# A change to a kernel

A Trainium2 kernel in raw Bass. Each change is traced through the code before it is run; then its result is given, and at the end why.

## The inputs

From the reference program:

~~~python
D_MODEL = 1024
BATCH = 1
SEQ = 256
DEPTH = 2
N_A_LAYERS = DEPTH // 2
N_B_LAYERS = DEPTH - N_A_LAYERS
EPS = 1e-6
NEG_INF = -1e30
GDN_QK_HEADS = 8
GDN_V_HEADS = 16
GDN_HEAD_DIM = 128
GDN_QK_DIM = GDN_QK_HEADS * GDN_HEAD_DIM
GDN_V_DIM = GDN_V_HEADS * GDN_HEAD_DIM
GDN_CONV_DIM = 2 * GDN_QK_DIM + GDN_V_DIM
GDN_IN_DIM = GDN_CONV_DIM + GDN_V_DIM + 2 * GDN_V_HEADS
GDN_CONV_WIDTH = 4
GDN_CHUNK = 64
SWA_Q_HEADS = 16
SWA_KV_HEADS = 4
SWA_GROUP = SWA_Q_HEADS // SWA_KV_HEADS
SWA_HEAD_DIM = 64
SWA_WINDOW = 128
SWA_BLOCK = 128
REL_BUCKETS = 32
REL_MAX_DISTANCE = 128
D_FF = 2816
FFN_CONV_WIDTH = 3
DEPTH_2 = 1
CHUNK = 64
Q_BLOCK = 128
GLA_HEADS = 4
GLA_DK = 128
GLA_DV = 256
GLA_LOWRANK = 16
GLA_GATE_TEMP = 16.0
MLA_HEADS = 8
MLA_Q_LORA = 384
MLA_KV_LORA = 256
MLA_NOPE = 128
MLA_ROPE = 64
MLA_V = 128
ROPE_THETA = 10000.0
D_FF_2 = ((8 * D_MODEL // 3 + 255) // 256) * 256
NORM_EPS = 1e-6
D_IN = sum(IN_SPLITS)
GLA_WIDTH = GLA_HEADS * GLA_DV
def setup_inputs(seed=0):
    out = dict(first_inputs(seed))
    for name, value in second_inputs(seed + 1).items():
        if name != "x":
            out[name + "_2"] = value
    return out
def setup_inputs(seed=0):
    import zlib
    import numpy as np
    out = dict(_drawn_inputs(seed))
    spreads = {}
    factors = {'kv_norm_w': 6.245,
     'b_norm_w': 8.0,
     'b_sinks': 15.092,
     'gla_norm_2': 27.816,
     'q_norm_2': 8.0,
     'kv_norm_2': 8.0,
     'b_gate_2': 8.0,
     'post_mix_norm_2': 3.307,
     'pre_ffn_norm_2': 3.408,
     'post_ffn_norm_2': 49.477,
     'b_a2_2': 3.87}
    for name, (base, spread) in spreads.items():
        noise = np.random.default_rng([zlib.crc32(name.encode()), seed]).standard_normal(out[name].shape)
        drawn = base * np.exp(spread * noise) if base else spread * noise
        out[name] = jnp.asarray(drawn.astype(out[name].dtype))
    for name, factor in factors.items():
        out[name] = (out[name] * factor).astype(out[name].dtype)
    return out
~~~

## The kernel

This version passes the check below. Parts that the changes do not touch are left out, as marked.

~~~python
from contextlib import ExitStack
import numpy as np
import concourse.bass as bass
from concourse import mybir
F32 = mybir.dt.float32
F32R = mybir.dt.float32r
I32 = mybir.dt.int32
ALU = mybir.AluOpType
ACT = mybir.ActivationFunctionType
AX = mybir.AxisListType
P = 128
SEQ, NT = 256, 2
D, KD = 1024, 8
UNIT = 1024
RING = 6
EPS = 1e-6
BIG = 1e30
VH = 16
QKH = 8
HD = 128
# ... lines 21 to 23 left out
GH, GDV = 4, 256
MH = 8
QL, KVL = 384, 256
# ... lines 27 to 31 left out
BASE, _n = {}, 0
for _name, _count in PLAN:
    BASE[_name] = _n
    _n += _count
UNITS = _n
COLS = [("a_norm", 8), ("ffn0_norm", 8), ("kv_norm", 8), ("b_norm", 8), ("ffn1_norm", 8),
# ... lines 38 to 40 left out
COL, _n = {}, 0
for _name, _count in COLS:
    COL[_name] = _n
    _n += _count
NCOLS = _n
# ... lines 46 to 52 left out
class Named(dict):
    def __getattr__(self, name):
        return self[name]
def unit(k, i=0):
    return Named(u=k + RING * i, q=k // RING + i, s=k % RING,
                           first=isinstance(i, int) and k + RING * i < RING)
def build(nc, x, stream, cols, tabs, rows, w_a2, rel_table, positions, out, band_scratch):
    with ExitStack() as ctx:
        def sb(name, shape, dt=F32):
            return ctx.enter_context(nc.sbuf_tensor(name, shape, dt))
        def sem(name):
            return ctx.enter_context(nc.semaphore(name))
        def sems(stage, names):
            return Named(**{n: sem(f"{stage}_{n}") for n in names.split()})
        raw = sb("raw", [P, RING, UNIT])
        whi = sb("whi", [P, RING, UNIT], F32R)
        wlo = sb("wlo", [P, RING, UNIT], F32R)
        xhi = sb("xhi", [P, 16, SEQ], F32R)
        xlo = sb("xlo", [P, 16, SEQ], F32R)
        fhi = sb("fhi", [P, 2, SEQ], F32R)
        flo = sb("flo", [P, 2, SEQ], F32R)
        resid = sb("resid", [P, NT, D])
        scr = sb("scr", [P, NT, D])
        col = sb("col", [P, NCOLS])
        tab = sb("tab", [P, NTABS])
# ... lines 78 to 84 stand in the diff
            n = int(np.prod(shape))
            assert offset + n <= AREA, (offset, n)
            v = area[:, offset:offset + n]
            if len(shape) == 2:
                v = v.rearrange("p (a b) -> p a b", a=shape[0])
            if len(shape) == 3:
                v = v.rearrange("p (a b c) -> p a b c", a=shape[0], b=shape[1])
            return v, offset + n
        ps = [ctx.enter_context(nc.psum_tensor(f"bank{b}", [P, 512], F32)) for b in range(8)]
        def tabv(name):
            n = dict(TABS)[name]
            return tab[:, TAB[name]:TAB[name] + n]
# ... lines 97 to 99 left out
        ident, ones, tri = tabv("ident"), tabv("ones"), tabv("tri")
        landed = [sem(f"landed{s}") for s in range(RING)]
        hi_ready, lo_ready, unit_done = sem("hi_ready"), sem("lo_ready"), sem("unit_done")
# ... lines 103 to 121 left out
        def three(out_ap, a_hi, a_lo, b_hi, b_lo, start, stop):
# ... lines 123 to 149 stand in the diff
            def link(ins):
                n[0] += 1
                ins.then_inc(s, 1)
                eng.wait_ge(s, n[0])
            return link
# ... lines 155 to 167 stand in the diff
                 "gla": [("gla_norm", 0)], "mla": [(None, 8)], "mixed": [(None, 0)],
                 "ffn2": [("pre_ffn", 0)]}
        TR = sems("turn", "ready turned hi lo")
# ... lines 171 to 189 stand in the diff
                for name, slot in TURNS[key]:
# ... lines 191 to 193 left out
        def turn_dve(dve, key):
            for pair in range(4):
                n = len(TURNS[key])
                dve.wait_ge(TR.hi, TB[key].split + 2 * n * (pair + 1))
                for name, slot in TURNS[key]:
                    for k in (2 * pair, 2 * pair + 1):
                        dve.scalar_tensor_tensor(
                            xlo[:, slot + k, :], ps[4 + pair][:, k % 2 * SEQ:k % 2 * SEQ + SEQ],
                            weight_of(name, k), xhi[:, slot + k, :].bitcast(F32), ALU.mult,
                            ALU.subtract).then_inc(TR.lo, 1)
# ... lines 204 to 231 stand in the diff
        ffn_a, _o = carve(_o, 2, SEQ)
        ACC = [[ps[0][:], ps[1][:]], [ps[2][:], ps[3][:]]]
        def ffn_unit(f, j, i, what):
            b = BASE[f"ffn{f}"]
            if what == "down":
                return unit(b + 3 * j + 4 if j < NF - 1 else b + 3 * NF - 1, i)
            half = 0 if what == "gate" else 1
            return unit(b + half if j == 0 else b + 3 * j - 1 + half, i)
        def ffn_pe(pe, f, conv):
            s = FS[f]
            bank_free, per_tile = (s.conv, 2) if conv else (s.act, 1)
            def up(j, i, reused):
# ... lines 244 to 256 stand in the diff
            with pe.Fori(0, (NF - 2) // 2) as i:
# ... lines 258 to 337 left out
        CV = sems("qkv", "first tap conv silu square turned copied_v copied_k")
        GT = sems("gate", "copied ba exp absx logs g beta cum cum_copied")
        QK, _o = carve(0, 16, SEQ)
        V, _o = carve(_o, NT, VH * HD)
        _groups = _o
        cy, _o = carve(_groups, 2, SEQ)
        csq, _o = carve(_o, P)
        cvt, _o = carve(_o, 2, SEQ)
        cba, _o = carve(_o, SEQ)
        bufs = []
        _o = _groups
        for m in range(2):
            bufs.append([])
            for t in range(NT):
# ... lines 352 to 357 left out
# ... lines 358 to 367 stand in the diff
            refill(act, BASE["ba"])
            act.wait_ge(GT.ba, 1)
# ... lines 370 to 378 left out
        def gates_dve(dve):
# ... lines 380 to 389 left out
            dve.scalar_tensor_tensor(gs(G), gs(G), -1.0,
# ... lines 391 to 398 stand in the diff
            mm.then_inc(GT.ba, 1)
            for b in range(32 + 2):
# ... lines 401 to 410 left out
# ... lines 411 to 425 stand in the diff
                act.wait_ge(CV.conv, b + 1)
# ... lines 427 to 433 left out
            def sum_squares(b):
                act.wait_ge(CV.turned, b + 1)
                for t in range(NT):
# ... lines 437 to 443 stand in the diff
                if b >= 2:
                    act.wait_ge(CV.silu, b - 1)
# ... lines 446 to 453 left out
        def qkv_dve(dve):
# ... lines 455 to 461 stand in the diff
                for tap in (1, 2, 3):
                    ins = dve.scalar_tensor_tensor(y[:, tap:SEQ], src[:, 0:SEQ - tap],
# ... lines 464 to 468 left out
                if b == 9:
                    dve.wait_ge(GT.cum, 1)
                    dve_link(dve.tensor_copy(gsc[:, GC * 32:GC * 32 + 32], ps[7][:, 0:32]))
                    dve.tensor_tensor(gsc[:, DEC * 32:DEC * 32 + 32], ps[7][:, 32:64],
                                      gsc[:, GC * 32:GC * 32 + 32], ALU.subtract).then_inc(GT.cum_copied, 1)
# ... lines 474 to 485 stand in the diff
        def by_head(i, t, g):
            c = i * 32 + t * 16 + 4 * g
            return gsc[:, c:c + 4].unsqueeze(2).broadcast_to([P, 4, P])
        def scalar(i, t, h):
            c = i * 32 + t * 16 + h
            return gsc[:, c:c + 1]
        def heads(bank, n=P):
# ... lines 493 to 495 left out
        def flat(buf):
            return buf.rearrange("p h c -> p (h c)")
        def group_cols(x, t, g):
            return x[:, t, g * 512:g * 512 + 512].rearrange("p (h c) -> p h c", h=4)
        def slot_of(k):
            return (k + 8) % 16
        def delta_pe(pe):
# ... lines 503 to 508 left out
            for p in range(2):
                if p:
                    pe.wait_ge(DN.o, 4 * p)
                for m, t in BOTH:
                    g, tok = 2 * p + m, slice(t * P, t * P + P)
                    for kq in range(2):
                        k, q = QK[:, 2 * g + kq, tok], QK[:, 8 + 2 * g + kq, tok]
# ... lines 516 to 523 stand in the diff
                        b = bufs[m][t]
                        if lv == 0:
                            pe.wait_ge(DN.init, 4 * p + i + 1)
# ... lines 527 to 536 left out
                    for i, (m, t) in enumerate(BOTH):
# ... lines 538 to 543 left out
                        mm.then_inc(DN.tpm, 1)
                for i in range(4):
                    pe.wait_ge(DN.updated, (p * LEVELS + LEVELS - 1) * 4 + i + 1)
# ... lines 547 to 555 stand in the diff
                    g = 2 * p + m
                    pe.wait_ge(DN.vn1, g + 1)
# ... lines 558 to 620 left out
        def delta_act(act):
# ... lines 622 to 631 stand in the diff
                for n in range(4 * LEVELS):
                    m, t = BOTH[n % 4]
                    act.wait_ge(DN.flipped, 4 * LEVELS * p + n + 1)
# ... lines 635 to 648 left out
            def split(pair):
                if pair == 4:
                    act.wait_ge(unit_done, BASE["wout"])
                act.wait_ge(DN.turned, pair + 1)
                s = slot_of(2 * pair)
                act.activation(xhi[:, s:s + 2, :].rearrange("p a b -> p (a b)"),
                               ps[4 + pair % 4][:], ACT.Copy, scale=colv("out_norm")).then_inc(DN.hi, 1)
# ... lines 656 to 673 left out
        def delta_dve(dve):
            dve.wait_ge(IN.tabs, 16)
            for m, t in BOTH:
# ... lines 677 to 683 stand in the diff
                return gs(i).rearrange("p t (h r) -> p t h r", r=2)
            def shared(i, q=0):
                return gs(i)[:, :, 8 * q:8 * q + 8].unsqueeze(3).broadcast_to([P, NT, 8, 2])
# ... lines 687 to 707 stand in the diff
                    for h in range(4):
                        hh, c = 4 * g + h, h // 2 * 256
# ... lines 710 to 714 left out
                for lv in range(LEVELS):
# ... lines 716 to 724 left out
                    for i, (m, t) in enumerate(BOTH):
# ... lines 726 to 729 left out
                        else:
                            product = flat(b.Pm)
# ... lines 732 to 741 stand in the diff
                    dve_link(dve.tensor_tensor(b0.Pm, heads(XB_[m][0]), by_head(BRK, 0, g), ALU.mult))
                    dve.tensor_tensor(b0.T, b0.Pm, by_head(RKDEC, 0, g), ALU.mult).then_inc(DN.vn1, 1)
                for m, (b0, b1) in enumerate(bufs):
# ... lines 745 to 751 stand in the diff
                    g = 2 * p + m
                    dve.wait_ge(DN.o1p, g + 1)
# ... lines 754 to 759 left out
                for m, (b0, b1) in enumerate(bufs):
                    g = 2 * p + m
                    dve.wait_ge(DN.o2p, g + 1)
# ... lines 763 to 769 stand in the diff
                    dve.tensor_tensor(v, v, by_head(ORS, t, c), ALU.mult).then_inc(DN.normed, 1)
            def split(pair):
                dve.wait_ge(DN.hi, pair + 1)
                s = slot_of(2 * pair)
                dve.scalar_tensor_tensor(xlo[:, s:s + 2, :].rearrange("p a b -> p (a b)"),
                                         ps[4 + pair % 4][:], colv("out_norm"),
                                         xhi[:, s:s + 2, :].rearrange("p a b -> p (a b)").bitcast(F32),
                                         ALU.mult, ALU.subtract).then_inc(DN.lo, 1)
# ... lines 778 to 790 left out
        AT = sems("attn", "scores maxed exps turned copied outs sunk total inverse")
# ... lines 792 to 801 left out
        PARTS = (slice(0, P), slice(P, 384))
        att_stat = sb("att_stat", [P, 4 * 32])
        def att(i, n):
            return att_stat[:, i * 32:i * 32 + 2 * n].rearrange("p (h t) -> p h t", t=NT)
# ... lines 806 to 856 left out
        def attention_finish(dve, a, extra):
            n, b = a.heads, a.base
            dve.wait_ge(AT.exps, b + n)
# ... lines 860 to 873 stand in the diff
            skewed = bass.AP(tensor=band_scratch.tensor, offset=band_scratch.offset + P - 1,
                             ap=[[BANDX, P], [P * 384, AH], [1, SEQ]])
            act.dma_start(bias_, skewed).then_inc(SW.bias, 16)
# ... lines 877 to 888 stand in the diff
                weights_still(pe, unit(BASE["wq"] + b), [ps[(2 + b) % 4][:, 0:SEQ]], KD, 8)
# ... lines 890 to 903 left out
            def copy(last, dst, bank, scale=1.0):
                act.wait_ge(unit_done, last + 1)
                act.activation(dst, ps[bank][:, 0:SEQ], ACT.Copy, scale=scale).then_inc(SW.copied, 1)
# ... lines 907 to 930 left out
        def swa_dve(dve):
# ... lines 932 to 940 left out
            turn_dve(dve, "attn")
# ... lines 942 to 948 stand in the diff
        LA, _s1 = carve(_o, NT, 512)
        ST, _o = carve(_o, 2, GH * GDV)
        GG, _o = carve(_o, NT, D)
# ... lines 952 to 962 left out
        row_post, _t = carve(14336, D)
        row_ffn, _t = carve(_t, D)
# ... lines 965 to 979 stand in the diff
                tokens_still(pe, unit(BASE["ckv"] + k), [[ps[2 + t][:, 0:KVL]] for t in range(NT)],
# ... lines 981 to 1047 left out
            for i in range(2):
# ... lines 1049 to 1055 stand in the diff
            for i in range(2):
# ... lines 1057 to 1073 left out
            pe.wait_ge(MX.ya_used, 4)
            attention_pe(pe, mla, scores, lambda h, t: VM[:, t, h * P:h * P + P])
# ... lines 1076 to 1082 stand in the diff
                tokens_still(pe, unit(BASE["w2"] + k), ACC, [k], 512, xhi, xlo, k == 0, k == KD - 1)
            turn_pe(pe, "ffn2", scr)
            ffn_pe(pe, 2, False)
        def block2_act(act):
            def copy(last, dst, bank, func=ACT.Copy, scale=1.0, done=MX.copied):
                act.wait_ge(unit_done, last + 1)
# ... lines 1089 to 1096 stand in the diff
            for name, n, dst, b0, width in (("cq", 4, CQ, 0, QL), ("ckv", 2, CKV, 2, KVL)):
# ... lines 1098 to 1176 left out
                refill(act, BASE["omla"] + k)
# ... lines 1178 to 1192 stand in the diff
# ... lines 1193 to 1200 left out
            dve.scalar_tensor_tensor(LA, LA, 0.0, LT, ALU.min, ALU.subtract).then_inc(MX.la, 1)
# ... lines 1202 to 1208 stand in the diff
            dve.wait_ge(MX.decays, 1)
# ... lines 1210 to 1226 left out
            for c in range(2 * NT):
# ... lines 1228 to 1232 left out
                for h in range(GH):
# ... lines 1234 to 1236 left out
                    if c == 0:
                        ins = dve.tensor_copy(new, kv)
                    else:
# ... lines 1240 to 1255 stand in the diff
            part = scr[:, 0, :].rearrange("p (a b) -> p a b", a=4)
# ... lines 1257 to 1274 left out
            attention_finish(dve, mla, lambda: None)
# ... lines 1276 to 1295 stand in the diff
        ang, _o = carve(0, SEQ)
# ... lines 1297 to 1320 left out
        def start_dve(dve):
            dve.memset(rel[32:33, :], -BIG).then_inc(IN.scaled, 1)
            dve_link(dve.memset(band[0:16, :], 0.0))
            dve.wait_ge(IN.band_ps, 1)
# ... lines 1325 to 1333 stand in the diff
            c1, c2 = 6.28125, float(np.float32(int((2 * np.pi - 6.28125) * 2 ** 20) / 2 ** 20))
# ... lines 1335 to 1349 left out
        def _(sp):
# ... lines 1351 to 1355 left out
                    load_unit(sp, unit(k, i))
# ... lines 1357 to 1363 stand in the diff
        def _(pool):
# ... lines 1365 to 1371 left out
        @block.scalar
# ... lines 1373 to 1379 stand in the diff
# ... lines 1380 to 1385 left out
# ... lines 1386 to 1398 stand in the diff
        @block.tensor
        def _(pe):
# ... lines 1401 to 1445 left out
    for lv in range(LEVELS):
# ... lines 1447 to 1469 left out
    order = [g[0], v[0], g[1], v[1], d[0]]
# ... lines 1471 to 1479 left out
    w2 = f["w_in_2"][0]
# ... lines 1481 to 1525 left out
    cols = np.concatenate([c[name].astype(np.float32) for name, _ in COLS], 1)
# ... lines 1527 to 1547 left out
~~~

## The check

Each version is built for the chip and then run in the instruction-level simulator with its race detector on. The run must end, and the outputs must be finite and agree with the reference within bounds. A version can fail by a data race, a semaphore race, a deadlock, NaN or inf, wrong values, a read of memory that it has not written, or a refusal by the build. The simulator fills memory that was never written with NaN and refuses most reads of bytes that still belong to an earlier tile.

## Change 1, to the kernel above

~~~diff
--- before.py
+++ after.py
@@ -78,7 +78,7 @@
         cosT = sb("cosT", [P, SEQ])
         sinT = sb("sinT", [P, SEQ])
         small = sb("small", [P, 48])
-        stat = sb("stat", [P, 64])
+        stat = sb("stat", [P, 72])
         AREA = 19100
         area = sb("area", [P, AREA])
         def carve(offset, *shape):
@@ -123,27 +123,31 @@
             nc.tensor.matmul(out_ap, a_hi, b_hi, start=start, stop=False)
             nc.tensor.matmul(out_ap, a_hi, b_lo, start=False, stop=False)
             return nc.tensor.matmul(out_ap, a_lo, b_hi, start=False, stop=stop)
-        def weights_still(pe, n, outs, kts, xs):
+        def weights_still(pe, n, outs, kts, xs, split=None):
             pe.wait_ge(lo_ready, n.u + 1)
             i = 0
             for o in outs:
                 for k in range(kts):
+                    if split:
+                        pe.wait_ge(TR.lo, split(k | 1))
                     w = slice(i * P, i * P + P)
                     mm = three(o, whi[:, n.s, w], wlo[:, n.s, w], xhi[:, xs + k, :], xlo[:, xs + k, :],
                                k == 0, k == kts - 1)
                     i += 1
             mm.then_inc(unit_done, 1)
-        def tokens_still(pe, n, banks, slots, width, ah, al, first, last):
+        def tokens_still(pe, n, banks, slots, width, ah, al, first, last, halves_first=False):
             pe.wait_ge(lo_ready, n.u + 1)
             halves = len(banks[0])
-            for t in range(NT):
+            order = [(t, h) for t in range(NT) for h in range(halves)]
+            if halves_first:
+                order = [(t, h) for h in range(halves) for t in range(NT)]
+            for t, h in order:
                 tok = slice(t * P, t * P + P)
-                for h in range(halves):
-                    for i, k in enumerate(slots):
-                        w0 = (i * halves + h) * width
-                        w = slice(w0, w0 + width)
-                        mm = three(banks[t][h], ah[:, k, tok], al[:, k, tok], whi[:, n.s, w],
-                                   wlo[:, n.s, w], first and i == 0, last and i == len(slots) - 1)
+                for i, k in enumerate(slots):
+                    w0 = (i * halves + h) * width
+                    w = slice(w0, w0 + width)
+                    mm = three(banks[t][h], ah[:, k, tok], al[:, k, tok], whi[:, n.s, w],
+                               wlo[:, n.s, w], first and i == 0, last and i == len(slots) - 1)
             mm.then_inc(unit_done, 1)
         def chain(eng, name):
             s, n = sem(name), [0]
@@ -155,13 +159,21 @@
         dve_link = chain(nc.vector, "dve_chain")
         act_link = chain(nc.scalar, "act_chain")
         root_tmp = sb("root_tmp", [P, 32])
-        def inverse_root(dve, y, w, eps, tmp):
-            dve_link(dve.tensor_scalar(w, w, eps, None, ALU.add))
+        def inverse_root(dve, y, w, n, eps, tmp):
+            dve_link(dve.tensor_scalar(w, w, 1.0 / n, eps, ALU.mult, ALU.add))
             dve_link(dve.tensor_scalar(tmp.bitcast(I32), w.bitcast(I32), 1, None, ALU.logical_shift_right))
             dve_link(dve.tensor_scalar(y.bitcast(I32), tmp.bitcast(I32), -1.0, float(0x5F3759DF), ALU.mult, ALU.add))
             for _ in range(3):
                 dve_link(dve.tensor_tensor(tmp, y, w, ALU.mult))
                 dve_link(dve.scalar_tensor_tensor(tmp, tmp, -0.5, y, ALU.mult, ALU.mult))
+                dve_link(dve.scalar_tensor_tensor(y, tmp, 1.5, y, ALU.add, ALU.mult))
+        def inverse_root_of_one(dve, y, w, n, eps, tmp):
+            dve_link(dve.tensor_scalar(w, w, -0.5 / n, -0.5 * eps, ALU.mult, ALU.add))
+            dve_link(dve.tensor_scalar(tmp.bitcast(I32), w.bitcast(I32), 1, None, ALU.logical_shift_right))
+            dve_link(dve.tensor_scalar(y.bitcast(I32), tmp.bitcast(I32), -1.0,
+                                       float(0x5F3759DF - 0x400000 + 0x40000000), ALU.mult, ALU.add))
+            for _ in range(3):
+                dve_link(dve.scalar_tensor_tensor(tmp, w, y, y, ALU.mult, ALU.mult))
                 dve_link(dve.scalar_tensor_tensor(y, tmp, 1.5, y, ALU.add, ALU.mult))
         TURNS = {"a": [("a_norm", 0)], "ffn0": [("ffn0_norm", 0)], "b": [("kv_norm", 0), ("b_norm", 8)],
                  "attn": [(None, 0)], "ffn1": [("ffn1_norm", 0)], "mix": [("pre_mix", 0)],
@@ -171,19 +183,27 @@
         TB, _i, _c = {}, 0, 0
         for _k, _v in TURNS.items():
             _c += 8 * len(_v)
-            TB[_k] = Named(ready=2 * _i, turned=4 * _i, split=_c - 8 * len(_v), done=_c)
+            TB[_k] = Named(ready=4 * _i, halves_first=_k in ("attn", "gla", "mla", "mixed"), turned=4 * _i, split=_c - 8 * len(_v), done=_c)
             _i += 1
         def weight_of(name, k):
             return 1.0 if name is None else colv(name, k % 2 if name == "gla_norm" else k)
         def turn_pe(pe, key, src):
-            for pair in range(4):
-                for t in range(NT):
-                    if pair == 0:
-                        pe.wait_ge(TR.ready, TB[key].ready + t + 1)
-                    for k in (2 * pair, 2 * pair + 1):
-                        c = k % 2 * SEQ + t * P
-                        mm = pe.transpose(ps[4 + pair][:, c:c + P], src[:, t, k * P:k * P + P], ident)
-                mm.then_inc(TR.turned, 1)
+            b = TB[key]
+            order = [(t, pair) for t in range(NT) for pair in range(4)]
+            if b.halves_first:
+                order = [(t, pair) for pair in range(4) for t in range(NT)]
+            for t, pair in order:
+                half = pair // 2
+                if pair % 2 == 0:
+                    pe.wait_ge(TR.ready, b.ready + 1 + (2 * half + t if b.halves_first else 2 * t + half))
+                for k in (2 * pair, 2 * pair + 1):
+                    c = k % 2 * SEQ + t * P
+                    mm = pe.transpose(ps[4 + pair][:, c:c + P], src[:, t, k * P:k * P + P], ident)
+                if t == NT - 1:
+                    mm.then_inc(TR.turned, 1)
+        def split_of(key, copy=0):
+            n = len(TURNS[key])
+            return lambda k: TB[key].split + 2 * n * (k // 2) + 2 * copy + k % 2 + 1
         def turn_act(act, key):
             for pair in range(4):
                 act.wait_ge(TR.turned, TB[key].turned + pair + 1)
@@ -204,28 +224,31 @@
         NORMS = {k: i for i, k in enumerate(["a", "ffn0", "b", "ffn1", "final", "mix", "post_mix",
                                              "ffn2", "post_ffn"])}
         squares, rescaled = sem("squares"), sem("rescaled")
-        def norm_act(act, key, ready, value, src=resid):
-            st = 4 * NORMS[key]
+        HALVES = [(t, h, slice(h * 512, h * 512 + 512)) for t in range(NT) for h in range(2)]
+        def norm_act(act, key, ready, value, src=None):
+            for i, (t, h, cols) in enumerate(HALVES):
+                st = 8 * NORMS[key] + i
+                act.wait_ge(ready, value(t, h))
+                act.activation(scr[:, t, cols], src[t][h] if src else resid[:, t, cols], ACT.Square,
+                               accum_out=stat[:, st:st + 1]).then_inc(squares, 1)
+        def norm_dve(dve, key, row=None, src=None):
+            n, base = NORMS[key], 8 * NORMS[key]
             for t in range(NT):
-                act.wait_ge(ready, value(t))
-                act.activation(scr[:, t, :], src[:, t, :], ACT.Square,
-                               accum_out=stat[:, st + t:st + t + 1]).then_inc(squares, 1)
-        def norm_dve(dve, key, row=None, src=resid):
-            i, st = NORMS[key], 4 * NORMS[key]
-            dve.wait_ge(squares, NT * (i + 1))
-            inverse_root(dve, stat[:, st + 2:st + 4], stat[:, st:st + 2], D * EPS, root_tmp[:, 0:2])
-            for t in range(NT):
-                r = stat[:, st + 2 + t:st + 3 + t]
-                ins = dve.tensor_scalar(scr[:, t, :], src[:, t, :], r, float(D) ** 0.5, ALU.mult, ALU.mult)
-                if row is None:
-                    ins.then_inc(TR.ready, 1)
-                elif key == "final":
-                    dve_link(ins)
-                    dve.tensor_tensor(resid[:, t, :], scr[:, t, :], row, ALU.mult).then_inc(rescaled, 1)
-                else:
-                    dve_link(ins)
-                    dve_link(dve.tensor_tensor(scr[:, t, :], scr[:, t, :], row, ALU.mult))
-                    dve.tensor_tensor(resid[:, t, :], resid[:, t, :], scr[:, t, :], ALU.add).then_inc(rescaled, 1)
+                a, b, r = (stat[:, base + i:base + i + 1] for i in (2 * t, 2 * t + 1, 4 + 2 * t))
+                tmp = stat[:, base + 5 + 2 * t:base + 6 + 2 * t]
+                dve.wait_ge(squares, 4 * n + 2 * t + 2)
+                dve_link(dve.tensor_tensor(a, a, b, ALU.add))
+                inverse_root_of_one(dve, r, a, D, EPS, tmp)
+                for h in range(2):
+                    cols = slice(h * 512, h * 512 + 512)
+                    x, y = resid[:, t, cols], scr[:, t, cols]
+                    if row is None:
+                        dve.tensor_scalar(y, x, r, None, ALU.mult).then_inc(TR.ready, 1)
+                    elif src is None:
+                        dve.scalar_tensor_tensor(x, x, r, row[:, cols], ALU.mult, ALU.mult).then_inc(rescaled, 1)
+                    else:
+                        dve_link(dve.scalar_tensor_tensor(y, src[t][h], r, row[:, cols], ALU.mult, ALU.mult))
+                        dve.tensor_tensor(x, x, y, ALU.add).then_inc(rescaled, 1)
         FS = {f: sems(f"ffn{f}", "first tap conv silu act hi lo resid") for f in range(3)}
         ffn_g, _o = carve(AREA - 6 * SEQ, 2, SEQ)
         ffn_v, _o = carve(_o, 2, SEQ)
@@ -244,13 +267,13 @@
                 for half, what in enumerate(("gate", "val")):
                     if reused:
                         pe.wait_ge(bank_free, per_tile * (j - 2) + 2 * per_tile * i + (half + 1 if conv else 1))
-                    weights_still(pe, ffn_unit(f, j, i, what), [ps[4 + j % 2 * 2 + half][:, 0:SEQ]], KD, 0)
+                    weights_still(pe, ffn_unit(f, j, i, what), [ps[4 + j % 2 * 2 + half][:, 0:SEQ]], KD, 0,
+                                  None if reused or j or half else split_of(f"ffn{f}"))
             def down(j, i, first=False, last=False):
                 pe.wait_ge(s.lo, j + 2 * i + 1)
                 p = j % 2
                 tokens_still(pe, ffn_unit(f, j, i, "down"), ACC, [0], 512, fhi[:, p:p + 1, :],
                              flo[:, p:p + 1, :], first, last)
-            pe.wait_ge(TR.lo, TB[f"ffn{f}"].done)
             up(0, 0, False)
             up(1, 0, False)
             down(0, 0, first=True)
@@ -358,10 +381,10 @@
                 bufs[m].append(b_)
         K1, _o = carve(_o, QKH, P)
         Z = carve(_groups, 2, NT * 512)[0]
-        gsc = sb("gsc", [P, 17 * 32])
+        gsc = sb("gsc", [P, 18 * 32])
         def gs(i, heads=16):
             return gsc[:, i * 32:i * 32 + 32].rearrange("p (t h) -> p t h", t=NT)
-        BETA, G, GC, EGC, NEGC, DEC, RK, NK, BRK, RK2B, RKDEC, ROQ, SSQ, TMP, TMP2, OSS, ORS = range(17)
+        BETA, G, GC, EGC, NEGC, DEC, RK, NK, BRK, RK2B, RKDEC, ROQ, SSQ, TMP, TMP2, OSS, ORS, NGC = range(18)
         def gates_act(act):
             act.wait_ge(unit_done, BASE["ba"] + 1)
             act.activation(cba[0:32, :], ps[0][0:32, 0:SEQ], ACT.Copy).then_inc(GT.copied, 1)
@@ -391,8 +414,7 @@
                                      small[:, 16:32].unsqueeze(1).broadcast_to([P, NT, 16]), ALU.mult,
                                      ALU.mult).then_inc(GT.g, 1)
         def qkv_pe(pe):
-            pe.wait_ge(TR.lo, TB["a"].done)
-            weights_still(pe, unit(BASE["ba"]), [ps[0][:, 0:SEQ]], KD, 0)
+            weights_still(pe, unit(BASE["ba"]), [ps[0][:, 0:SEQ]], KD, 0, split_of("a"))
             pe.wait_ge(GT.copied, 1)
             for t in range(NT):
                 mm = pe.transpose(ps[7][:, t * 32:t * 32 + 32], cba[0:32, t * P:t * P + P], ident[0:32, 0:32])
@@ -411,15 +433,15 @@
                 c = b - 2
                 if c >= 0:
                     pe.wait_ge(CV.silu, c + 1)
-                    if 2 <= c < 10:
-                        pe.wait_ge(CV.copied_k, c - 1)
-                    elif c >= 18:
-                        pe.wait_ge(CV.copied_v, c - 17)
-                    elif c >= 2:
-                        pe.wait_ge(CV.square, 2 * c - 2)
+                    if 3 <= c < 11:
+                        pe.wait_ge(CV.copied_k, c - 2)
+                    elif c >= 19:
+                        pe.wait_ge(CV.copied_v, c - 18)
+                    elif c >= 3:
+                        pe.wait_ge(CV.square, 2 * c - 4)
                     for t in range(NT):
                         src = QK[:, c, t * P:t * P + P] if c < 16 else cvt[:, c % 2, t * P:t * P + P]
-                        mm = pe.transpose(ps[5 + c % 2][:, t * P:t * P + P], src, ident)
+                        mm = pe.transpose(ps[4 + c % 3][:, t * P:t * P + P], src, ident)
                     mm.then_inc(CV.turned, 1)
         def qkv_act(act):
             def finish(b):
@@ -437,7 +459,7 @@
                     if b or t:
                         act.wait_ge(CV.square, 2 * b + t)
                     c = SSQ * 32 + t * 16 + b
-                    act.activation(csq, ps[5 + b % 2][:, t * P:t * P + P], ACT.Square,
+                    act.activation(csq, ps[4 + b % 3][:, t * P:t * P + P], ACT.Square,
                                    accum_out=gsc[:, c:c + 1]).then_inc(CV.square, 1)
             for b in range(32):
                 act.wait_ge(unit_done, BASE["qkv"] + b + 1)
@@ -455,7 +477,7 @@
             def copy_v(b):
                 dve.wait_ge(CV.turned, b + 1)
                 dve.tensor_copy(V[:, :, (b - 16) * P:(b - 15) * P],
-                                ps[5 + b % 2][:, 0:SEQ].rearrange("p (t c) -> p t c", t=NT)).then_inc(CV.copied_v, 1)
+                                ps[4 + b % 3][:, 0:SEQ].rearrange("p (t c) -> p t c", t=NT)).then_inc(CV.copied_v, 1)
             for b in range(32):
                 src, y = ps[(b + 1) % 4], cy[:, b % 2, :]
                 dve.wait_ge(CV.first, b + 1)
@@ -474,12 +496,12 @@
                 if 4 <= b < 12:
                     h = b - 4
                     dve.wait_ge(CV.square, 2 * h + 2)
-                    dve.tensor_copy(K1[:, h, :], ps[5 + h % 2][:, 0:P]).then_inc(CV.copied_k, 1)
+                    dve.tensor_copy(K1[:, h, :], ps[4 + h % 3][:, 0:P]).then_inc(CV.copied_k, 1)
                 if b >= 19:
                     copy_v(b - 3)
             for b in (29, 30, 31):
                 copy_v(b)
-        DN = sems("delta", "setup diff decay mat init prod masked tpm updated flipped tt r1 vn1p vn1 o1p s1p s1 kqs r2 "
+        DN = sems("delta", "setup decay mat init prod masked tpm updated flipped tt r1 vn1p vn1 o1p s1p s1 kqs r2 "
                   "vn2p vn2 o2p o squares normed cleared gated z_silu turned hi lo resid exps")
         XB_, YB_ = ((ps[0], ps[2]), (ps[4], ps[6])), ((ps[1], ps[3]), (ps[5], ps[7]))
         BOTH = [(m, t) for m in range(2) for t in range(NT)]
@@ -516,8 +538,9 @@
                         pe.matmul(XB_[m][t][:, kq * 256:kq * 256 + P], k, k, start=True, stop=True)
                         pe.matmul(XB_[m][t][:, kq * 256 + P:kq * 256 + 256], k, q, start=True, stop=True)
                     for h in range(4):
-                        mm = pe.matmul(YB_[m][t][:, h * P:h * P + P],
-                                       scalar(G, t, 4 * g + h).broadcast_to([P, P]), tri, start=True, stop=True)
+                        pe.matmul(YB_[m][t][:, h * P:h * P + P],
+                                  scalar(G, t, 4 * g + h).broadcast_to([P, P]), tri, start=True, stop=False)
+                        mm = pe.matmul(YB_[m][t][:, h * P:h * P + P], ident, tabv("future"), start=False, stop=True)
                     mm.then_inc(DN.setup, 1)
                 for lv in range(LEVELS):
                     for i, (m, t) in enumerate(BOTH):
@@ -547,9 +570,10 @@
                     flip(p, LEVELS - 1, i)
                 pe.wait_ge(DN.tt, 4 * LEVELS * (p + 1))
                 for m, (b0, b1) in enumerate(bufs):
-                    pe.wait_ge(DN.r1, 2 * p + m + 1)
+                    pe.wait_ge(DN.r1, 4 * p + 2 * m + 1)
                     for h in range(4):
-                        mm = pe.matmul(XB_[m][0][:, h * P:h * P + P], b0.TT[:, h, :], b0.M[:, h, :],
+                        mm = pe.matmul(XB_[m][0][:, h * P:h * P + P], b0.TT[:, h, :],
+                                       V[:, 0, (2 * p + m) * 512 + h * P:(2 * p + m) * 512 + h * P + P],
                                        start=True, stop=True)
                     mm.then_inc(DN.vn1p, 1)
                 for m, (b0, b1) in enumerate(bufs):
@@ -622,10 +646,17 @@
             act.wait_ge(GT.cum_copied, 1)
             act.activation(gsc[:, EGC * 32:EGC * 32 + 32], gsc[:, GC * 32:GC * 32 + 32], ACT.Exp).then_inc(DN.exps, 1)
             act.activation(gsc[:, DEC * 32:DEC * 32 + 32], gsc[:, DEC * 32:DEC * 32 + 32], ACT.Exp).then_inc(DN.exps, 1)
+            act.wait_ge(DN.exps, 3)
             for p in range(2):
                 for i, (m, t) in enumerate(BOTH):
-                    act.wait_ge(DN.diff, 4 * p + i + 1)
-                    act.activation(flat(bufs[m][t].T), flat(bufs[m][t].T), ACT.Exp).then_inc(DN.decay, 1)
+                    act.wait_ge(DN.setup, 4 * p + i + 1)
+                    if p:
+                        act.wait_ge(DN.o, 4)
+                    for h in range(4):
+                        hh = 8 * p + 4 * m + h
+                        ins = act.activation(bufs[m][t].T[:, h, :], YB_[m][t][:, h * P:h * P + P], ACT.Exp,
+                                             bias=scalar(NGC, t, hh))
+                    ins.then_inc(DN.decay, 1)
                 for i, (m, t) in enumerate(BOTH):
                     act.wait_ge(DN.mat, 4 * p + i + 1)
                     act.activation(bufs[m][t].T, ident.unsqueeze(1).broadcast_to([P, 4, P]), ACT.Copy).then_inc(DN.init, 1)
@@ -677,7 +708,7 @@
                 dve.memset(bufs[m][t].Pm, 0.0).then_inc(DN.cleared, 1)
             w, rk, nk = (gsc[:, i * 32:i * 32 + 32] for i in (SSQ, RK, NK))
             dve.wait_ge(CV.square, 32)
-            inverse_root(dve, rk, w, EPS, root_tmp[:])
+            inverse_root(dve, rk, w, 1, EPS, root_tmp[:])
             dve_link(dve.tensor_tensor(nk, w, rk, ALU.mult))
             dve.wait_ge(DN.exps, 2)
             def pairs(i):
@@ -687,21 +718,12 @@
             dve_link(dve.tensor_tensor(pairs(BRK), pairs(BETA), shared(RK), ALU.mult))
             dve_link(dve.tensor_tensor(pairs(RK2B), pairs(BRK), shared(RK), ALU.mult))
             dve_link(dve.tensor_tensor(pairs(RKDEC), pairs(DEC), shared(RK), ALU.mult))
+            dve.tensor_scalar(gs(NGC), gs(GC), -1.0, None, ALU.mult).then_inc(DN.exps, 1)
             dve_link(dve.tensor_scalar(gs(NEGC), gs(EGC), -1.0, None, ALU.mult))
             dve_link(dve.tensor_copy(pairs(TMP), shared(NK)))
             dve_link(dve.tensor_copy(pairs(ROQ), shared(RK, 1)))
             dve_link(dve.tensor_scalar(gs(ROQ), gs(ROQ), float(HD) ** -0.5, None, ALU.mult))
             for p in range(2):
-                for i, (m, t) in enumerate(BOTH):
-                    g, b = 2 * p + m, bufs[m][t]
-                    dve.wait_ge(DN.setup, 4 * p + i + 1)
-                    if p:
-                        dve.wait_ge(DN.o, 4)
-                    for h in range(4):
-                        ins = dve.scalar_tensor_tensor(b.T[:, h, :], YB_[m][t][:, h * P:h * P + P],
-                                                       scalar(GC, t, 4 * g + h), tabv("future"),
-                                                       ALU.subtract, ALU.min)
-                    ins.then_inc(DN.diff, 1)
                 for i, (m, t) in enumerate(BOTH):
                     g, b = 2 * p + m, bufs[m][t]
                     dve.wait_ge(DN.decay, 4 * p + i + 1)
@@ -732,10 +754,10 @@
                             dve.wait_ge(DN.masked, p * LEVELS * 4 + i + 1)
                         left = blocks(flat(b.T), s, 0)
                         dve.tensor_tensor(left, left, blocks(product, s, 0), ALU.subtract).then_inc(DN.updated, 1)
-                for m, (b0, b1) in enumerate(bufs):
-                    g = 2 * p + m
-                    dve.tensor_tensor(b0.M, group_cols(V, 0, g), by_head(TMP, 0, g), ALU.mult).then_inc(DN.r1, 1)
-                    dve_link(dve.tensor_tensor(b1.M, group_cols(V, 1, g), by_head(TMP, 1, g), ALU.mult))
+                    if 1 <= lv <= 4:
+                        m, t = BOTH[lv - 1]
+                        v = group_cols(V, t, 2 * p + m)
+                        dve.tensor_tensor(v, v, by_head(TMP, t, 2 * p + m), ALU.mult).then_inc(DN.r1, 1)
                 for m, (b0, b1) in enumerate(bufs):
                     g = 2 * p + m
                     dve.wait_ge(DN.vn1p, g + 1)
@@ -745,7 +767,8 @@
                     g = 2 * p + m
                     dve.wait_ge(DN.kqs, g + 1)
                     dve_link(dve.tensor_tensor(b1.Pm, heads(XB_[m][1]), by_head(NEGC, 1, g), ALU.mult))
-                    dve.tensor_tensor(b1.M, b1.M, b1.Pm, ALU.add).then_inc(DN.r2, 1)
+                    dve.wait_ge(DN.r1, 4 * p + 4)
+                    dve.tensor_tensor(b1.M, group_cols(V, 1, g), b1.Pm, ALU.add).then_inc(DN.r2, 1)
                     dve.wait_ge(DN.r2, g + 1)
                     dve_link(dve.tensor_tensor(b1.Pm, heads(YB_[m][1]), by_head(EGC, 1, g), ALU.mult))
                 for m in range(2):
@@ -763,7 +786,7 @@
                     dve_link(dve.tensor_tensor(b1.Pm, heads(XB_[m][1]), b1.Pm, ALU.add))
                     dve.tensor_tensor(group_cols(V, 1, g), b1.Pm, by_head(ROQ, 1, g), ALU.mult).then_inc(DN.o, 1)
             dve.wait_ge(DN.squares, 32)
-            inverse_root(dve, gsc[:, ORS * 32:ORS * 32 + 32], gsc[:, OSS * 32:OSS * 32 + 32], HD * EPS, root_tmp[:])
+            inverse_root(dve, gsc[:, ORS * 32:ORS * 32 + 32], gsc[:, OSS * 32:OSS * 32 + 32], HD, EPS, root_tmp[:])
             for c in range(4):
                 for t in range(NT):
                     v = group_cols(V, t, c)
@@ -860,14 +883,14 @@
             extra()
             dve_link(dve.reciprocal(att(3, n), att(1, n)))
             dve.wait_ge(AT.outs, b + n)
-            for t in range(NT):
-                for half in range(2):
-                    hs = n // 2
-                    ins = dve.tensor_tensor(
+            hs = n // 2
+            for half in range(2):
+                for t in range(NT):
+                    dve.tensor_tensor(
                         a.AO[:, t, half * 512:half * 512 + 512].rearrange("p (h c) -> p h c", h=hs),
                         ACC[t][half].rearrange("p (h c) -> p h c", h=hs),
-                        att(3, n)[:, half * hs:half * hs + hs, t:t + 1].broadcast_to([P, hs, a.width]), ALU.mult)
-                ins.then_inc(TR.ready, 1)
+                        att(3, n)[:, half * hs:half * hs + hs, t:t + 1].broadcast_to([P, hs, a.width]),
+                        ALU.mult).then_inc(TR.ready, 1)
         SW = sems("swa", "bias row_final row_b cleared copied resid")
         def swa_load(act):
             act.wait_ge(IN.band_out, 16)
@@ -877,12 +900,12 @@
             act.dma_start(row_final, rows["final"].broadcast_to([P, D])).then_inc(SW.row_final, 16)
             act.dma_start(row_b_a2, rows["b_a2"].broadcast_to([P, 512])).then_inc(SW.row_b, 16)
         def swa_pe(pe):
-            pe.wait_ge(TR.lo, TB["b"].done)
             for b in range(2):
-                weights_still(pe, unit(BASE["kv"] + b), [ps[b][:, 0:SEQ]], KD, 0)
+                weights_still(pe, unit(BASE["kv"] + b), [ps[b][:, 0:SEQ]], KD, 0, None if b else split_of("b"))
             for k in range(2):
                 tokens_still(pe, unit(BASE["kv"] + 2 + k), [[ps[4][:, 0:SEQ]], [ps[5][:, 0:SEQ]]],
                              [4 * k + i for i in range(4)], SEQ, xhi, xlo, k == 0, k == 1)
+            pe.wait_ge(TR.lo, TB["b"].done)
             for b in range(8):
                 if b >= 2:
                     pe.wait_ge(SW.copied, b + 1 if b >= 4 else b - 1)
@@ -942,7 +965,7 @@
             add_residual(dve, BASE["wo"] + KD - 1, SW.resid)
         MX = sems("mix", "w_a2 row_gate row_post row_ffn copied la_made la_x la_ln la suffix decays kdec "
                   "c_squares c_ready c_turned c_hi c_lo gates_in sigmoid kv state o o_squares up_copied "
-                  "rope_made roped ya_used w2_copied")
+                  "rope_made roped ya_used")
         GV, _o = carve(0, NT, D)
         GK, _o = carve(_o, NT, 512)
         GQT, _o = carve(_o, GH, SEQ)
@@ -965,15 +988,14 @@
         QP, _t = carve(16384, 4, SEQ)
         W_A2, _t = carve(17408, 512)
         KP, _t = carve(17920, SEQ)
-        MIXED = carve(0, NT, D)[0]
         mla = Named(heads=MH, width=P, share=1, base=AH, S=swa.S, PT=swa.PT, AO=carve(6144, NT, D)[0])
         DC = att_stat[:, 0:16]
         OSQ, CSQ = att_stat[:, 32:48], att_stat[:, 64:72]
         CHUNKS = ("gk0", "gv0", "gv1", "gg0", "gg1", "gates0", "gates1", "gates2", "gates3")
         def block2_pe(pe):
             turn_pe(pe, "mix", scr)
-            pe.wait_ge(TR.lo, TB["mix"].done)
             for k in range(4):
+                pe.wait_ge(TR.lo, split_of("mix")(2 * k + 1))
                 tokens_still(pe, unit(BASE["cq"] + k), [[ps[t][:, 0:QL]] for t in range(NT)], [2 * k, 2 * k + 1],
                              QL, xhi, xlo, k == 0, k == 3)
             for k in range(2):
@@ -1049,7 +1071,7 @@
                 pe.wait_ge(MX.up_copied, 4 + 2 * i)
                 banks = (ps[6], ps[7]) if i == 0 else (ps[4], ps[5])
                 weights_still(pe, unit(BASE["kn"] + i), [b[:, c:c + SEQ] for b in banks for c in (0, SEQ)], 2, 11)
-            pe.wait_ge(TR.ready, TB["gla"].ready + 2)
+            pe.wait_ge(TR.ready, TB["gla"].ready + 4)
             for i in range(2):
                 tokens_still(pe, unit(BASE["vm"] + i), ACC, [11 + i], 512, xhi, xlo, i == 0, i == 1)
             pe.wait_ge(MX.up_copied, 10)
@@ -1076,7 +1098,8 @@
             turn_pe(pe, "mla", mla.AO)
             for k in range(KD):
                 pe.wait_ge(TR.lo, TB["mla"].split + k + 1)
-                tokens_still(pe, unit(BASE["omla"] + k), ACC, [8 + k], 512, xhi, xlo, k == 0, k == KD - 1)
+                tokens_still(pe, unit(BASE["omla"] + k), ACC, [8 + k], 512, xhi, xlo, k == 0, k == KD - 1,
+                             halves_first=True)
             turn_pe(pe, "mixed", GA)
             for k in range(KD):
                 pe.wait_ge(TR.lo, TB["mixed"].split + k + 1)
@@ -1089,8 +1112,8 @@
                 act.activation(dst, bank, func, scale=scale).then_inc(done, 1)
             act.wait_ge(FS[1].resid, 1)
             act.dma_start(W_A2[0:16, :], w_a2).then_inc(MX.w_a2, 16)
-            norm_act(act, "final", FS[1].resid, lambda t: 2 * t + 2)
-            norm_act(act, "mix", rescaled, lambda t: t + 1)
+            norm_act(act, "final", FS[1].resid, lambda t, h: 2 * t + h + 1)
+            norm_act(act, "mix", rescaled, lambda t, h: 2 * t + h + 1)
             turn_act(act, "mix")
             act.dma_start(scr[:].rearrange("p t c -> p (t c)"),
                           rows["b_gate"].broadcast_to([P, 2 * D])).then_inc(MX.row_gate, 16)
@@ -1178,15 +1201,11 @@
             turn_act(act, "mixed")
             for k in range(KD):
                 refill(act, BASE["w2"] + k)
-            for i in range(4):
-                copy(BASE["w2"] + 7, MIXED[:, i // 2, i % 2 * 512:i % 2 * 512 + 512], ACC[i // 2][i % 2], done=MX.w2_copied)
-            norm_act(act, "post_mix", MX.w2_copied, lambda t: 2 * t + 2, MIXED)
-            norm_act(act, "ffn2", rescaled, lambda t: t + 3)
+            norm_act(act, "post_mix", unit_done, lambda t, h: BASE["ffn2"], ACC)
+            norm_act(act, "ffn2", rescaled, lambda t, h: 5 + 2 * t + h)
             turn_act(act, "ffn2")
             ffn_act(act, 2, False)
-            for i in range(4):
-                copy(UNITS - 1, MIXED[:, i // 2, i % 2 * 512:i % 2 * 512 + 512], ACC[i // 2][i % 2], done=MX.w2_copied)
-            norm_act(act, "post_ffn", MX.w2_copied, lambda t: 2 * t + 6, MIXED)
+            norm_act(act, "post_ffn", unit_done, lambda t, h: UNITS, ACC)
         def block2_dve(dve):
             dve.wait_ge(SW.row_final, 16)
             norm_dve(dve, "final", row_final)
@@ -1202,7 +1221,7 @@
             dve.wait_ge(MX.c_squares, 4)
             for i, (src, width) in enumerate(((CQ, QL), (CKV, KVL))):
                 ss, r = CSQ[:, 2 * i:2 * i + 2], CSQ[:, 4 + 2 * i:6 + 2 * i]
-                inverse_root(dve, r, ss, width * EPS, root_tmp[:, 0:2])
+                inverse_root(dve, r, ss, width, EPS, root_tmp[:, 0:2])
                 for t in range(NT):
                     ins = dve.tensor_scalar(src[:, t, :], src[:, t, :], r[:, t:t + 1], None, ALU.mult)
             ins.then_inc(MX.c_ready, 1)
@@ -1240,16 +1259,15 @@
                         ins = dve.scalar_tensor_tensor(new, old, DC[:, i:i + 1], kv, ALU.mult, ALU.add)
                 ins.then_inc(MX.state, 1)
             dve.wait_ge(MX.o_squares, 8)
-            inverse_root(dve, OSQ[:, 8:16], OSQ[:, 0:8], GDV * EPS, root_tmp[:, 0:8])
-            for t in range(NT):
-                for half in range(2):
+            inverse_root(dve, OSQ[:, 8:16], OSQ[:, 0:8], GDV, EPS, root_tmp[:, 0:8])
+            for half in range(2):
+                for t in range(NT):
                     i = 8 + t * GH + half * 2
                     o = OG[:, t, half * 512:half * 512 + 512]
                     dve_link(dve.tensor_tensor(o.rearrange("p (h c) -> p h c", h=2),
                                                ACC[t][half].rearrange("p (h c) -> p h c", h=2),
                                                OSQ[:, i:i + 2].unsqueeze(2).broadcast_to([P, 2, GDV]), ALU.mult))
-                    ins = dve.tensor_tensor(o, o, GG[:, t, half * 512:half * 512 + 512], ALU.mult)
-                ins.then_inc(TR.ready, 1)
+                    dve.tensor_tensor(o, o, GG[:, t, half * 512:half * 512 + 512], ALU.mult).then_inc(TR.ready, 1)
             dve.wait_ge(MX.rope_made, 1)
             dve.wait_ge(IN.rope, 1)
             dve.wait_ge(IN.sin, 2)
@@ -1276,20 +1294,19 @@
             turn_dve(dve, "mla")
             dve.wait_ge(unit_done, BASE["omla"] + KD)
             dve.wait_ge(MX.ya_used, 4)
-            for t in range(NT):
-                for half in range(2):
+            for half in range(2):
+                for t in range(NT):
                     a, b = (g[:, t, half * 512:half * 512 + 512] for g in (GA, GB))
                     dve_link(dve.tensor_tensor(b, b, ACC[t][half], ALU.mult))
-                    ins = dve.tensor_tensor(a, a, b, ALU.add)
-                ins.then_inc(TR.ready, 1)
+                    dve.tensor_tensor(a, a, b, ALU.add).then_inc(TR.ready, 1)
             turn_dve(dve, "mixed")
             dve.wait_ge(MX.row_post, 16)
-            norm_dve(dve, "post_mix", row_post, MIXED)
+            norm_dve(dve, "post_mix", row_post, ACC)
             norm_dve(dve, "ffn2")
             turn_dve(dve, "ffn2")
             ffn_dve(dve, 2, False)
             dve.wait_ge(MX.row_ffn, 16)
-            norm_dve(dve, "post_ffn", row_ffn, MIXED)
+            norm_dve(dve, "post_ffn", row_ffn, ACC)
         IN = sems("in", "tabs ident cols small pos rel x0 x1 band_ps band band_out sin scaled rope angle")
         rel = sb("rel", [P, 16])
         band = sb("band", [P, 384])
@@ -1325,9 +1342,6 @@
             dve.tensor_copy(band[0:16, 0:BANDX], ps[1][0:16, 0:BANDX]).then_inc(IN.band, 1)
             dve.wait_ge(IN.cols, 16)
         def start_dve_late(dve):
-            for name, n, width in (("out_norm", 1, HD), ("gla_norm", 2, GDV), ("q_norm", 3, QL), ("kv2_norm", 2, KVL)):
-                c = col[:, COL[name]:COL[name] + n]
-                dve_link(dve.tensor_scalar(c, c, float(width) ** 0.5, None, ALU.mult))
             dve.wait_ge(IN.pos, 16)
             dve_link(dve.tensor_copy(ang, posi))
             dve_link(dve.tensor_scalar(ang, ang, colv("inv_freq"), None, ALU.mult))
@@ -1357,7 +1371,7 @@
             for k in range(UNITS // RING * RING, UNITS):
                 load_unit(sp, unit(k))
             for t in range(NT):
-                sp.wait_ge(rescaled, 2 * NT + t + 1)
+                sp.wait_ge(rescaled, 4 * NT + 2 * t + 2)
                 sp.dma_start(out[t * P:t * P + P, :], resid[:, t, :]).then_inc(out_done, 16)
             sp.wait_ge(out_done, 16 * NT)
         @block.gpsimd
@@ -1373,7 +1387,7 @@
         def _(act):
             load_parameters(act)
             act.wait_ge(IN.x0, 16)
-            norm_act(act, "a", IN.x1, lambda t: 16)
+            norm_act(act, "a", IN.x1, lambda t, h: 16)
             round_unit(act, unit(0))
             round_unit(act, unit(1))
             act.wait_ge(IN.cols, 16)
@@ -1386,13 +1400,13 @@
             delta_act(act)
             act.wait_ge(DN.resid, 1)
             swa_load(act)
-            norm_act(act, "ffn0", DN.resid, lambda t: 2 * t + 2)
+            norm_act(act, "ffn0", DN.resid, lambda t, h: 2 * t + h + 1)
             turn_act(act, "ffn0")
             ffn_act(act, 0, True)
-            norm_act(act, "b", FS[0].resid, lambda t: 2 * t + 2)
+            norm_act(act, "b", FS[0].resid, lambda t, h: 2 * t + h + 1)
             turn_act(act, "b")
             swa_act(act)
-            norm_act(act, "ffn1", SW.resid, lambda t: 2 * t + 2)
+            norm_act(act, "ffn1", SW.resid, lambda t, h: 2 * t + h + 1)
             turn_act(act, "ffn1")
             ffn_act(act, 1, True)
             block2_act(act)
~~~

### Trace

1. Hunks in order.
- `stat` grows from 64 to 72 columns.
- `weights_still` gains per-pair `TR.lo` waits; `tokens_still` gains an order flag.
- `inverse_root` takes `n`; `inverse_root_of_one` is new.
- `TB.ready` becomes `4 * _i`; `turn_pe` is reordered; `split_of` is new.
- `norm_act`/`norm_dve` work in half rows and may read PSUM through `ACC`.
- `up` takes a split; `gsc` gains `NGC`; the qkv transposes use banks 4 to 6.
- In delta, `future` is added on PE, ACT does the exp from PSUM, and V is scaled in place.
- `attention_finish`, gla and mixed signal per half; swa and mix waits are relaxed.
- MIXED, its copies and the column scaling go; the output waits change.

2. Does `stat` fit? There are nine NORMS, base 8*8=64 at most. Columns base+0..3 hold the sums, r is at 4 and 6, tmp at 5 and 7, so the last is 71. Fits. Together `stat` and `gsc` grow 160 bytes per partition.

3. Is the seed in `inverse_root_of_one` right? w becomes -0.5v with v = sum/n+eps. Its bits are 0x80000000 + bits(v) - 0x800000; a logical shift by one gives 0x40000000 + bits(v)/2 - 0x400000. The constant `0x5F3759DF - 0x400000 + 0x40000000` minus that leaves 0x5F3759DF - bits(v)/2, positive and inside int32. The Trainium skill's page on DVE scalar operands says logical shifts are exact on the 32-bit lane, so the sign bit is not extended. The step is tmp = w*y*y = -0.5vy², then (tmp+1.5)*y, which is Newton's. The pointer scalar y is [P,1], as are all callers' columns.

4. Is every scale consistent? `inverse_root` now gives 1/sqrt(w/n+eps); the removed loop multiplied out_norm, gla_norm, q_norm and kv2_norm by sqrt(width), and their callers pass HD, GDV, QL and KVL. rk uses n=1, unchanged. The norms drop `float(D) ** 0.5`. These agree.

5. Norm counts. `squares` gains 4 per norm; DVE waits 4n+2t+2, both halves of t. `rescaled`: final gives 1..4 and mix waits 2t+h+1; post_mix gives 5..8 and ffn2 waits 5+2t+h; post_ffn gives 9..12 and SP waits 10 and 12. In final, DVE writes `resid` only after ACT has squared that row.

6. Bank conflict with `ACC` as source? DVE on t=0 reads banks 0 and 1 after two squares, while ACT reads banks 2 and 3. DVE on t=1 starts after all four. The instruction has one PSUM input, the row being in SBUF. ACT waits `BASE["ffn2"]`; PE executes the w2 units just before ffn2, so that count is w2's end. Post_ffn waits `UNITS`. PE next writes `ACC` in `down(0, 0)`, after ffn2's TR.ready and TR.lo, which follow DVE's reads.

7. `turn_pe`. Token-first: the waits at (0,0),(0,2),(1,0),(1,2) are ready+1,2,3,4, matching `norm_dve`'s t-then-h issue. Half-first: pair 0 waits 1,2 and pair 2 waits 3,4, matching half-then-t in `attention_finish`, gla and mixed. The four keys so flagged are exactly those producers. `TR.turned` rises once per pair, on the last token, still four per key; matmuls complete in program order, so token 0 is covered. vm's wait becomes `ready + 4`, all four.

8. Does an early split let PE overwrite a bank still being read? For ffn, `up(0, 0, False)` gate writes ps[4] after split(1), base+2, when DVE has read pair 0 wholly; ps[5] comes after k=7. For "b", n=2 and split(7)=base+14; DVE has then left pairs 0..2 and pair 3's first copy. The next units write ps[0], ps[1], then ps[4] and ps[5], pairs 0 and 1, both read. The wq slots 8..15 wait for `done`. For mix, trip k waits both slots 2k and 2k+1, writing banks 0 and 1. For "a", split(7) equals done, before ps[7] is written.

9. qkv on three banks. c=3 reuses c=0's bank 4: `copied_k` ≥ 1, and that copy itself waits on both squares. c=10 waits 8 for block 7. c=11 waits square 18, block 8 complete. c=18 waits 32, block 15. c=19 waits `copied_v` 1, block 16; c=31 waits 13, block 28. The readers' indices became `4 + b % 3` and, in the K1 copy, `4 + h % 3`. PE needs copies issued one DVE trip earlier than before, so no cycle is made. Unit outputs use `(b + 1) % 4`, banks 0 to 3, and gates use 7. Delta then writes ps[4], whose last tenant is c=30; the waits at delta_pe's head are in lines left out. Bank 5, in the same group, already had a qkv tenant.

10. Delta decay. Each h does start=True then `ident` times `future` with start=False, immediately. A later h's start clears the bank's bits but not data, as the Trainium skill's PSUM page says, and no earlier group is still open. Does adding equal the old `min`? It does if `future` is 0 where allowed and hugely negative elsewhere, since allowed differences are at most zero; the table's values are left out. PE already reads `tri` from the same `tab`; the load waits are also left out.

11. NGC and ACT's ordering. DVE waits exps 2, writes NGC and makes it 3; ACT waits 3. ACT's two increments precede and no wait is ambiguous. hh = 8p+4m+h equals 4g+h. For p=1 ACT waits `DN.o` 4 before overwriting T, the removed DVE wait having moved along. PE reuses YB only after `DN.init`, which ACT issues after its decay reads. DVE's mat step reads XB, another bank.

12. V in place. lv=1..4 scales BOTH[0..3], r1 reaching 4p+4. PE for m=0 waits 4p+1, BOTH[0]=(0,0); for m=1 waits 4p+3, BOTH[2]=(1,0), exactly the t=0 tiles it reads. DVE waits 4p+4 before reading the t=1 tiles. The block sits inside the lv loop and runs four times provided LEVELS is at least 5, as 128-wide doubling gives. Outputs overwrite V t=0 only after PE's vn1p and o1p. TMP was linked before. b1.M is now first rewritten at r2, later than before.

13. omla's half-first order only permutes distinct banks within one unit; its single increment is on the last matmul.

14. Weighing: the riskiest access is ACT's exp straight from YB with `future` folded in; `DN.setup`, `DN.exps` 3 and `DN.init` order it, leaving the table's unprinted values. Next is the shift of a negative word, which the lane rule covers. No printed line yields a failure, so a pass is forecast.

Verdict before the run: it passes the check (chance of passing: 80 in 100).

### Result

The version passed the check.

## Why change 1 passed

A near version failed with a data race:

~~~text
PsumBankConflict: PSUM bank conflict (core 0): PE WRITE(bank4) and the earlier DVE READ(bank4) both use PSUM bank 4, partitions 0-31, and nothing orders them: the earlier instruction is DVE instruction #490 and engine PE is only synchronized with DVE instructions through #489.
[cut]
~~~

From that version to this one:

~~~diff
--- before.py
+++ after.py
@@ -130,5 +130,5 @@
                 for k in range(kts):
                     if split:
-                        pe.wait_ge(TR.lo, split(k))
+                        pe.wait_ge(TR.lo, split(k | 1))
                     w = slice(i * P, i * P + P)
                     mm = three(o, whi[:, n.s, w], wlo[:, n.s, w], xhi[:, xs + k, :], xlo[:, xs + k, :],
~~~

The place that could break most easily is the first gate unit of `up(0, 0, False)`. It writes `ps[4 + j % 2 * 2 + half]`, that is `ps[4]`, while `turn_dve` may still be reading the transposed activations from `ps[4 + pair]`.

For pair 0, k=0 reads columns 0 to 255 of bank 4 and k=1 reads 256 to 511. In the near version, `split(k)` with k=0 and n=1 gives `TB[key].split + 1`. That covers only the first of these reads, so PE's first matmul into `ps[4][:, 0:SEQ]` may meet the k=1 read. The message fits: PE is synchronized through #489 and the read is #490. Of the units that take `split`, only the ffn gate writes bank 4, so these are the k=0 and k=1 instructions of an ffn turn; the message does not say which ffn.

`split(k | 1)` makes that first wait `TB[key].split + 2`, so both reads are over. ACT's reads of the pair are covered too, since `turn_dve` waits for `TR.hi` of the whole pair first. Bank 5 is written only after k=7.

The rule is that two engines may not touch one bank and quadrant unordered, even at disjoint columns. The message states the bank and partitions, and the Trainium skill's PSUM page agrees. In the "a" and "b" callers the unit that takes `split` writes bank 0.

The trace in hindsight. Step 8 decided it: "after split(1), base+2, when DVE has read pair 0 wholly" names the very wait that the near version lacks. Step 14 ranked another access, ACT's exp from `YB_`, as the riskiest.



Several steps leaned on lines left out: 6 on the order of `PLAN`, 9 on the head of `delta_pe`, 10 on the values of `future` and the table load, 12 on `LEVELS` being at least 5. Step 11 assumed that PE does not touch `YB_` before its `DN.init` wait, with part of that loop left out. The pass settles these for the simulator's check only; no run on a chip is shown.

To carry over. When one wait for all transposed tiles is split into waits per tile, check which PSUM bank the consumer writes first. The wait must cover every pending read of that bank, not only the tile that the matmul consumes.
